# A change to a kernel

A Trainium2 kernel in raw Bass. Each change is traced through the code before it is run; then its result is given, and at the end why.

## The inputs

From the reference program:

~~~python
D_MODEL = 1024
BATCH = 1
SEQ = 1024
DEPTH = 2
DEC_BATCH = 8
DEC_SEQ = 16
PAST_LEN = 128
CHUNK = 64
N_A_LAYERS = DEPTH // 2
N_B_LAYERS = DEPTH - N_A_LAYERS
RET_HEADS = 4
RET_DK = D_MODEL // RET_HEADS
RET_DV = 2 * RET_DK
RET_QK_W = RET_HEADS * RET_DK
RET_VW = RET_HEADS * RET_DV
RET_IN = 2 * RET_QK_W + 2 * RET_VW
ROPE_BASE = 10000.0
FOX_HEADS = 8
FOX_KV_HEADS = 4
FOX_GROUP = FOX_HEADS // FOX_KV_HEADS
FOX_DH = 128
FOX_W = FOX_HEADS * FOX_DH
FOX_IN = 2 * FOX_W
KV_W = FOX_KV_HEADS * FOX_DH
KV_OUT = 2 * KV_W + FOX_HEADS
Q_BLOCK = 128
EPS = 1e-6
kernel_name = 'yoco_retention_fox_streaming_step'
F32 = jnp.float32
_drawn_inputs = setup_inputs
def setup_inputs(seed: int = 0) -> dict:
    key = jax.random.key(seed)
    ks = jax.random.split(key, 32)
    D = D_MODEL
    nrm = jax.random.normal
    s_d = D ** -0.5
    return {
        'x_prompt': nrm(ks[0], (BATCH, SEQ, D), F32),
        'x_sample': nrm(ks[1], (DEC_BATCH, DEC_SEQ, D), F32),
        'state_ret': 0.05 * nrm(ks[2], (N_A_LAYERS, DEC_BATCH, RET_HEADS, RET_DK, RET_DV), F32),
        'cache_k': nrm(ks[3], (DEC_BATCH, PAST_LEN, FOX_KV_HEADS, FOX_DH), F32),
        'cache_v': nrm(ks[4], (DEC_BATCH, PAST_LEN, FOX_KV_HEADS, FOX_DH), F32),
        'cache_logf': jax.nn.log_sigmoid(2.0 + nrm(ks[5], (DEC_BATCH, PAST_LEN, FOX_HEADS), F32)),
        'c_prompt': nrm(ks[6], (BATCH, D), F32),
        'c_sample': nrm(ks[7], (DEC_BATCH, D), F32),
        'a_norm_g': 1.0 + 0.02 * nrm(ks[8], (N_A_LAYERS, D), F32),
        'a_ada_w': 0.5 * s_d * nrm(ks[9], (N_A_LAYERS, D, 3 * D), F32),
        'a_ada_b': 0.02 * nrm(ks[10], (N_A_LAYERS, 3 * D), F32),
        'a_w_in': s_d * nrm(ks[11], (N_A_LAYERS, D, RET_IN), F32),
        'a_gn_g': 1.0 + 0.02 * nrm(ks[12], (N_A_LAYERS, RET_VW), F32),
        'a_w_out': (RET_VW ** -0.5) * nrm(ks[13], (N_A_LAYERS, RET_VW, D), F32),
        'kv_norm_g': 1.0 + 0.02 * nrm(ks[14], (D,), F32),
        'kv_ada_w': 0.5 * s_d * nrm(ks[15], (D, 2 * D), F32),
        'kv_ada_b': 0.02 * nrm(ks[16], (2 * D,), F32),
        'kv_w': s_d * nrm(ks[17], (D, KV_OUT), F32),
        'kv_fb': 2.0 + 0.1 * nrm(ks[18], (FOX_HEADS,), F32),
        'k_norm_g': 1.0 + 0.02 * nrm(ks[19], (FOX_DH,), F32),
        'b_norm_g': 1.0 + 0.02 * nrm(ks[20], (N_B_LAYERS, D), F32),
        'b_ada_w': 0.5 * s_d * nrm(ks[21], (N_B_LAYERS, D, 3 * D), F32),
        'b_ada_b': 0.02 * nrm(ks[22], (N_B_LAYERS, 3 * D), F32),
        'b_w_in': s_d * nrm(ks[23], (N_B_LAYERS, D, FOX_IN), F32),
        'b_q_norm_g': 1.0 + 0.02 * nrm(ks[24], (N_B_LAYERS, FOX_DH), F32),
        'b_w_out': (FOX_W ** -0.5) * nrm(ks[25], (N_B_LAYERS, FOX_W, D), F32),
    }
def setup_inputs(seed=0):
    import zlib
    import numpy as np
    out = dict(_drawn_inputs(seed))
    spreads = {}
    factors = {'cache_logf': 6.835,
     'a_gn_g': 8.0,
     'kv_norm_g': 2.98,
     'k_norm_g': 2.89,
     'b_norm_g': 8.0,
     'b_ada_b': 7.695,
     'b_q_norm_g': 8.0}
    for name, (base, spread) in spreads.items():
        noise = np.random.default_rng([zlib.crc32(name.encode()), seed]).standard_normal(out[name].shape)
        drawn = base * np.exp(spread * noise) if base else spread * noise
        out[name] = __import__('jax').numpy.asarray(drawn.astype(out[name].dtype))
    for name, factor in factors.items():
        out[name] = (out[name] * factor).astype(out[name].dtype)
    return out
~~~

## The kernel

This version passes the check below. Parts that the changes do not touch are left out, as marked.

~~~python
from contextlib import ExitStack, contextmanager
import numpy as np
import concourse.bass as bass
from concourse import mybir
F32 = mybir.dt.float32
F32R = mybir.dt.float32r
ALU = mybir.AluOpType
ACT = mybir.ActivationFunctionType
AX = mybir.AxisListType
P = 128
D = 1024
SEQ = 1024
DEC_BATCH, DEC_SEQ, PAST = 8, 16, 128
TOKENS = SEQ + DEC_BATCH * DEC_SEQ
TILES = TOKENS // P
PT = SEQ // P
RH, DK, DV = 4, 256, 512
VW = RH * DV
FH, KVH, DH = 8, 4, 128
KT = D // P
CW = 512
SUBS = 4
KS = KT // SUBS
NB3 = 384
# ... lines 25 to 27 left out
BR = 32
ROOM = 14976
AT_NF, AT_CK, AT_CKT, AT_NFS, AT_Q = 0, 1024, 5120, 6144, 8192
AT_LATE, AT_V, AT_K, AT_MASK = 9216, 11776, 14336, 14848
def tables():
    f = np.float32
    pos = np.concatenate([np.arange(SEQ), PAST + np.tile(np.arange(DEC_SEQ), DEC_BATCH)]).astype(f)
    half = DK // 2
# ... lines 36 to 64 left out
class Program:
    def __init__(self, nc, ctx, dram, table):
        self.nc, self.ctx, self.dram, self.table = nc, ctx, dram, table
        self.raw = self.sb("w_raw", [P, 2, KS, CW])
        with ExitStack() as below:
            below.enter_context(nc.sbuf_tensor("below_w", [P, KT * CW], F32))
            ada_0 = below.enter_context(nc.sbuf_tensor("ada_w0", [P, KT, CW], F32))
            below.enter_context(nc.sbuf_tensor("between_w", [P, KT * CW], F32))
# ... lines 73 to 78 left out
        self.hi_done = self.sem("w_hi_done")
        self.ident = self.sb("ident", [P, P])
# ... lines 81 to 83 left out
        self.cT = self.sb("cT", [P, KT, BR])
        self.mod_a = [self.sb(f"mod_a{m}", [P, KT, DEC_BATCH + 1]) for m in range(3)]
        self.mod_b = [self.sb(f"mod_b{m}", [P, KT, DEC_BATCH + 1]) for m in range(3)]
    def sb(self, name, shape, dt=F32):
        return self.ctx.enter_context(self.nc.sbuf_tensor(name, shape, dt))
    def sem(self, name):
        return self.ctx.enter_context(self.nc.semaphore(name))
# ... lines 91 to 130 left out
def split_hi(pr, act, chunk, slot, sub, gain=None):
    act.wait_ge(pr.raw_landed[sub % 2], chunk * (SUBS // 2) * 32 + (sub // 2 + 1) * 32)
    if gain is None:
        act.copy(pr.w_hi[:, slot, sub * KS:(sub + 1) * KS, :], pr.raw[:, sub % 2]).then_inc(pr.hi_done, 1)
        return
    for i in range(KS):
        k = sub * KS + i
        ins = act.activation(pr.w_hi[:, slot, k, :], pr.raw[:, sub % 2, i], ACT.Copy, scale=gain[:, k:k + 1])
    ins.then_inc(pr.hi_done, 1)
def split_lo(pr, dve, chunk, slot, sub, gain=None):
    dve.wait_ge(pr.hi_done, chunk * SUBS + sub + 1)
    if gain is None:
        dve.tensor_tensor(pr.w_lo[:, slot, sub * KS:(sub + 1) * KS, :], pr.raw[:, sub % 2],
                          pr.w_hi[:, slot, sub * KS:(sub + 1) * KS, :].bitcast(F32), ALU.subtract).then_inc(pr.raw_split, 1)
# ... lines 145 to 147 left out
        ins = dve.scalar_tensor_tensor(pr.w_lo[:, slot, k, :], pr.raw[:, sub % 2, i], gain[:, k:k + 1],
                                       pr.w_hi[:, slot, k, :].bitcast(F32), ALU.mult, ALU.subtract)
# ... lines 150 to 158 left out
def intake(pr, room, x_rows, weights, after):
    nc, dr = pr.nc, pr.dram
    ROT, RT = 4, 12
    CHUNKS = 8
    AHEAD = 4
    BLOCK = 2 * P
    hT_hi, hT_lo = pr.hT_hi, pr.hT_lo
    def tiles_of(c):
# ... lines 167 to 180 stand in the diff
        return t // 2 if t % 2 and t < 2 * SUBS else None
    with ExitStack() as ctx:
        sb = lambda n, s, dt=F32: ctx.enter_context(nc.sbuf_tensor(f"in_{n}", s, dt))
        ps = lambda n, s: ctx.enter_context(nc.psum_tensor(f"in_{n}", s, F32))
        sem = lambda n: pr.sem("in_" + n)
        x = room[:, 0:TILES * D]
        xv = x.rearrange("p (t d) -> p t d", t=TILES)
        xs, ht = (room[:, o:o + 2 * TOKENS].rearrange("p (a c) -> p a c", a=2) for o in (TILES * D, TILES * D + 2 * TOKENS))
        off = [0]
        def part_of_x(n):
            off[0] += n
            assert off[0] <= TILES * D
            return x[:, off[0] - n:off[0]]
# ... lines 194 to 210 stand in the diff
        ada_rows = view(room, TILES * D + 4 * TOKENS, CW)
        fold = view(room, TILES * D + 4 * TOKENS + CW, BR)
        stat = sb("stat", [P, 3, TILES])
# ... lines 214 to 227 stand in the diff
        stored = [sem(f"stored{s}") for s in range(4)]
        side_landed = [sem(f"side_landed{e}") for e in range(2)]
        side_tab, side_c_ready, side_used, rows_read = sem("side_tab"), sem("side_c_ready"), sem("side_used"), sem("rows_read")
        side_turned, side_mod, gate_stored = sem("side_turned"), sem("side_mod"), sem("gate_stored")
        VALUES = TILES * (CHUNKS - ROT)
# ... lines 233 to 242 left out
        def _(sp):
            def side_load(q):
                for e in range(2):
# ... lines 246 to 250 left out
                    for h, (w, c0) in enumerate(halves):
                        sp.dma_start(side_w[e][:, 2 * h:2 * h + 2], w[k * P:(k + 1) * P, c0:c0 + 2 * CW].rearrange("p (j c) -> p j c", j=2)).then_inc(side_landed[e], 16)
            def ada_block(m):
                if m >= 2:
                    sp.wait_ge(*summed[m - 2])
                for e in range(2):
                    rows = slice(4 * e * P, 4 * (e + 1) * P)
                    for h in range(2):
# ... lines 259 to 264 stand in the diff
            sp.dma_start(c_rows[0:DEC_BATCH], dr["c_sample"]).then_inc(c_in, 16)
# ... lines 266 to 284 stand in the diff
                sp.dma_start(side_bias[rows, 0, :], dr[f"{m}_ada_b"][0:1, 4 * CW:6 * CW].rearrange("o (j c) -> (o j) c", c=CW)).then_inc(side_tab, 16)
            for r, m in ((1, "kv"), (2, "b")):
                sp.dma_start(side_bias[:, r, :], dr[f"{m}_ada_b"][0:1, 0:4 * CW].rearrange("o (j c) -> (o j) c", c=CW)).then_inc(side_tab, 16)
            for c in range(CHUNKS):
                for t in range(tiles_of(c)):
# ... lines 290 to 299 left out
        def _(pool):
            pool.wait_ge(*cleared)
            for h in range(2):
                src = dr["a_ada_b"][0:1, h * D:(h + 1) * D].rearrange("o (m c) -> o m c", m=4)
# ... lines 304 to 310 stand in the diff
                for m, g in ((1, "kv_norm_g"), (2, "b_norm_g")):
                    pool.dma_start(pr.norm_g[:, m, :], dr[g].rearrange("a (k p) -> p (a k)", p=P)).then_inc(bias_in, 16)
                pool.dma_start(pr.gn_g[:, :, :], dr["a_gn_g"].rearrange("a (n k p) -> p (a n) k", p=P, k=KT)).then_inc(bias_in, 16)
            for sub in range(2, SUBS):
                split_lo(pr, pool, 0, 0, sub)
            for c in range(CHUNKS):
# ... lines 317 to 323 stand in the diff
                        place = slice(t * P, (t + 1) * P), slice((c - ROT) * CW, (c - ROT + 1) * CW)
                        pool.wait_ge(evac, tile_no(c, t) + 1)
                        pool.dma_start(dr["v_hi"][place], ost[:, s, :]).then_inc(stored[s], 16)
                        pool.wait_ge(*low_done(TILES * (c - ROT) + t))
                        pool.dma_start(dr["v_lo"][place], ost[:, s + 1, :]).then_inc(stored[s + 1], 16)
                    if (c, t) == gates_at:
                        pool.wait_ge(rows_read, 1)
                        for j in range(4):
                            dst = dr["gate"][j // 2, :, (j % 2) * CW:(j % 2 + 1) * CW].rearrange("b (a c) -> b a c", a=4)
                            pool.dma_start(dst, side_rows[0][BR * j:BR * j + DEC_BATCH + 1]).then_inc(gate_stored, 16)
            pr.qk_stored = [(stored[s], 16 * (RT // 4)) for s in range(4)]
            pr.v_stored = [[(stored[s], 16 * (RT + (TILES * (h + 1) + 1 - s // 2) // 2)) for s in range(4)] for h in range(RH)]
            pr.intake_stored = pr.v_stored[-1]
            pr.intake_gates = [(gate_stored, 64)]
            pr.intake_free = [(side_used, 2 * len(slots)), (side_turned, 2), (side_mod, 2), (evac, tile_no(CHUNKS - 1, TILES - 1) + 1), low_done(VALUES - 1)]
        @block.scalar
        def _(act):
# ... lines 341 to 367 stand in the diff
                    s, use = slot_of(c, t)
                    at = (c, t + 2)
                    if at in slot_at:
                        q = slot_at[at]
# ... lines 372 to 383 stand in the diff
                            act.wait_ge(*low_done(m - 2))
                        dst = ost[:, s, :] if t == PT else ost[:, s, :].bitcast(F32R)
                        act.copy(dst, ps_o[:, bank(c, t), :]).then_inc(evac, 1)
                    i = split_at(c, t)
                    if i is not None:
                        split_hi(pr, act, c + 1, (c + 1) % 2, i)
        @block.tensor
        def _(pe):
            def ada(m):
                pe.wait_ge(ada_in[m % 2], 64 * (m // 2 + 1))
                if m:
                    pe.wait_ge(*mods_out[m - 1])
                for e in range(2):
                    for j in range(4):
                        ins = pe.matmul(ps_side[BR * j:BR * (j + 1), :], pr.cT[:, 4 * e + j, :], pr.ada[m % 2][:, 4 * e + j, :],
                                        start=e == 0, stop=e == 1, tile_position=(0, BR * j), skip_group_check=True)
                ins.then_inc(ada_done, 1)
            def fold_rows(m):
                pe.wait_ge(*rows_out[m])
# ... lines 403 to 420 stand in the diff
                                        start=k + m == 0, stop=k == KT - 1 and m == 2)
                else:
                    for m, (h, w) in enumerate(((hT_hi, pr.w_hi), (hT_hi, pr.w_lo), (hT_lo, pr.w_hi))):
                        ins = pe.matmul(ps_o[:, bank(c, t), :], h[:, k, t * P:(t + 1) * P], w[:, s, k, :],
                                        start=k + m == 0, stop=k == KT - 1 and m == 2)
                if k == KT - 1:
                    ins.then_inc(out_done, 1)
            def side_steps(q):
                r = q // 4
# ... lines 430 to 436 stand in the diff
                        pe.matmul(ps_side[BR * j:BR * (j + 1), :], sel_bias[:, j, :], side_bias[:, r, :],
                                  start=True, stop=True, tile_position=(0, BR * j), skip_group_check=True)
                pe.wait_ge(side_c_ready, q + 1)
                for e in range(2):
                    pe.wait_ge(side_landed[e], 32 * q + 32)
                    for j in range(4):
                        ins = pe.matmul(ps_side[BR * j:BR * (j + 1), :], side_c[:, q % 2, e, :], side_w[e][:, j, :],
                                        start=False, stop=True, tile_position=(0, BR * j), skip_group_check=True)
                    ins.then_inc(side_used, 1)
            def side_end(r):
                pe.wait_ge(rows_read, r + 1)
                if r == 2:
                    pe.wait_ge(side_mod, 1)
# ... lines 450 to 459 stand in the diff
                ins = pe.transpose(ps_t[:, 2, k * BR:(k + 1) * BR], c_silu[:, k * P:(k + 1) * P], pr.ident[0:BR, 0:BR])
            ins.then_inc(ada_done, 1)
            pe.wait_ge(*cT_ready)
# ... lines 463 to 484 stand in the diff
                            pe.wait_ge(*low_done(n - RT * ROT - 3))
                    for k in range(KT):
# ... lines 487 to 489 left out
                    if (c, t) in end_at:
                        side_end(end_at[c, t])
        @block.vector
        def _(dve):
            def scaled_rows(g):
                part = slice(3 * g, 3 * g + 3)
                dve.wait_ge(*squared[g])
                dve.tensor_scalar(stat[:, 1, part], stat[:, 0, part], 1.0 / D, EPS, ALU.mult, ALU.add).then_inc(prepared, 1)
                dve.wait_ge(*root_of[g])
                dve.reciprocal(pr.rstd[:, part], stat[:, 2, part]).then_inc(prepared, 1)
                dve.wait_ge(*inverted[g])
                for t in range(3 * g, 3 * g + 3):
                    dve.tensor_scalar(xv[:, t], xv[:, t], pr.rstd[:, t:t + 1], None, ALU.mult).then_inc(prepared, 1)
            def rows(m):
# ... lines 504 to 506 left out
                dve.tensor_tensor(ada_rows, ps_side, ada_bias[:, m, :], ALU.add).then_inc(prepared, 1)
            def mods(m):
                dve.wait_ge(*folded[m])
                new = ps_side[:, 0:4 * BR].rearrange("p (a b) -> p a b", a=4)[:, :, 0:DEC_BATCH + 1]
                dve.tensor_copy(pr.mod_b[0][:, 2 * m:2 * m + 2, :], new[:, 0:2])
# ... lines 512 to 533 stand in the diff
            dve.wait_ge(*c_turned)
# ... lines 535 to 551 stand in the diff
            chain = Chain(dve, own)
            for c in range(CHUNKS):
                for t in range(tiles_of(c)):
                    i = split_at(c, t)
# ... lines 556 to 562 stand in the diff
                        x1, x2 = stage[:, s1, 0:NB3], stage[:, s2, 0:NB3]
                        co, si = cs[:, 0, n * NB3:(n + 1) * NB3], cs[:, 1, n * NB3:(n + 1) * NB3]
                        a, b = tmp[:, 0, 0:NB3], tmp[:, 1, 0:NB3]
# ... lines 566 to 568 left out
                        if m > 1:
                            dve.wait_ge(rotated, m - 1)
                        chain.link(dve.tensor_tensor(a, x1, co, ALU.mult))
                        chain.link(dve.tensor_tensor(b, x2, si, ALU.mult))
                        dve.tensor_tensor(ost[:, s1, 0:NB3], a, b, ALU.subtract).then_inc(rotated, 1)
                        dve.wait_ge(rotated, m)
                        chain.link(dve.tensor_tensor(a, x2, co, ALU.mult))
                        chain.link(dve.tensor_tensor(b, x1, si, ALU.mult))
                        dve.tensor_tensor(ost[:, s2, 0:NB3], a, b, ALU.add).then_inc(rotated, 1)
                    if c >= ROT:
                        (s, use), m = slot_of(c, t), TILES * (c - ROT) + t
                        dve.wait_ge(evac, tile_no(c, t) + 1)
                        dve.wait_ge(stored[s + 1], 16 * use)
                        dve.tensor_tensor(ost[:, s + 1, :].bitcast(F32R), ps_o[:, bank(c, t), :], ost[:, s, :], ALU.subtract).then_inc(rotated, 1)
                    if (c, t) in rows_at:
                        r = rows_at[c, t]
                        dve.wait_ge(side_used, 8 * (r + 1))
                        if r:
                            dve.wait_ge(rotated, RT * ROT)
                        dve.tensor_copy(side_rows[r], quarter(ps_side)).then_inc(rows_read, 1)
                    if (c, t) in end_at:
                        r = end_at[c, t]
                        dve.wait_ge(side_turned, r)
                        modulation(pr, dve, r, ps_t[:, 2, :]).then_inc(side_mod, 1)
                    if c and i is not None:
                        split_lo(pr, dve, c + 1, (c + 1) % 2, i)
def trunk(pr, room, x_rows, weights, after):
    nc, dr = pr.nc, pr.dram
# ... lines 597 to 603 left out
    hT_hi, hT_lo = pr.hT_hi, pr.hT_lo
# ... lines 605 to 608 left out
    with ExitStack() as ctx:
        sb = lambda n, s, dt=F32: ctx.enter_context(nc.sbuf_tensor(f"trunk_{n}", s, dt))
# ... lines 611 to 622 left out
        gate = at(9216, 2, D)
# ... lines 624 to 628 left out
        part = lambda o, n: pr.parts[:, o:o + n]
# ... lines 630 to 652 left out
        stat = sb("stat", [P, 3, T])
# ... lines 654 to 657 left out
        ps = ctx.enter_context(nc.psum_tensor("trunk_ps", [P, 8, 512], F32))
        PS_S, PS_O, PS_U, PS_STR, PS_T = 2, 3, 4, 6, 7
        STRIP = [(3, PS_S), (0, PS_U), (1, PS_U + 1), (2, PS_T)]
        ps_t = ps[:, 4:8, :].rearrange("p (a b) c -> p a b c", a=2)
# ... lines 662 to 676 left out
        x_in = [sem(f"x_in{i}") for i in range(4)]
        gate_in = [sem(f"gate_in{i}") for i in range(2)]
        tab_in, wf_in = sem("tab_in"), sem("wf_in")
        turned, hi_done, h_ready, scaled, shifted = sem("turned"), sem("hi_done"), sem("h_ready"), sem("scaled"), sem("shifted")
        xs_ready = sem("xs_ready")
        out_done, evac_dve, evac_act = sem("out_done"), sem("evac_dve"), sem("evac_act")
        added, squared, var, root, recip = sem("added"), sem("squared"), sem("var"), sem("root"), sem("recip")
# ... lines 684 to 705 left out
        pr.tail_in = pr.sem("tail_in")
# ... lines 707 to 925 left out
        def _(pe):
# ... lines 927 to 976 left out
            def strips(h, q):
# ... lines 978 to 991 left out
                for j, bank in STRIP:
                    part = slice(BR * j, BR * (j + 1))
# ... lines 994 to 1003 left out
            def turn(i):
                s = i // T
                if s == 0:
                    pe.wait_ge(o_in[i % 2], 16 * (i // 2 + 1))
                else:
                    pe.wait_ge(xs_ready, i - T + 1)
                if i >= 2:
                    if (i - 2) // T < 1:
                        pe.wait_ge(h_ready, i - 1)
                    else:
                        pe.wait_ge(scaled, i - 2 - T + 1)
                if s == 2 and i % T < 2:
                    pe.wait_ge(f_own, 3)
                if i < 2:
                    pe.wait_ge(strip_new, 16 * RH)
                    pe.wait_ge(half_ready, 2 * T)
                    pe.wait_ge(o_scaled, T * RH)
                for k in range(KT):
                    ins = pe.transpose(ps_t[:, i % 2, k // 4, (k % 4) * P:(k % 4 + 1) * P], rows[:, i % 2, k * P:(k + 1) * P], pr.ident[:, :])
                ins.then_inc(turned, 1)
# ... lines 1024 to 1112 left out
        def _(act):
# ... lines 1114 to 1116 left out
            def high(i):
                tok = slice((i % T) * P, (i % T + 1) * P)
                if i < T:
                    act.wait_ge(turned, i + 1)
                    act.copy(hT_hi[:, :, tok], k_of(i % 2)).then_inc(hi_done, 1)
                else:
                    act.wait_ge(shifted, i - T + 1)
                    act.copy(hT_hi[:, :, tok], z[:, :, :]).then_inc(hi_done, 1)
            def scaled_rows(i):
                t = i % T
                act.wait_ge(turned, i - 1)
                act.activation(rows[:, i % 2], x1[:, t], ACT.Copy, scale=stat[:, 2, t:t + 1]).then_inc(xs_ready, 1)
# ... lines 1129 to 1198 left out
        def _(pool):
            def shift(i):
                t, mod = i % T, i // T
                B = pr.mod_b[mod]
# ... lines 1203 to 1295 left out
        def _(dve):
# ... lines 1297 to 1351 left out
            def half_low(t, half):
                dve.wait_ge(half_hi, 2 * t + half + 1)
                part = slice(4 * half, 4 * half + 4)
                tok = slice(t * P, (t + 1) * P)
                dve.tensor_tensor(hT_lo[:, part, tok], ps[:, PS_T, :].rearrange("p (k c) -> p k c", c=P), hT_hi[:, part, tok].bitcast(F32), ALU.subtract).then_inc(half_ready, 1)
            def low(i):
                tok = slice((i % T) * P, (i % T + 1) * P)
                dve.wait_ge(hi_done, i + 1)
                src = k_of(i % 2) if i < T else z[:, :, :]
                dve.tensor_tensor(hT_lo[:, :, tok], src, hT_hi[:, :, tok].bitcast(F32), ALU.subtract).then_inc(h_ready, 1)
            def scale(i):
                t, mod = i % T, i // T
                A = pr.mod_a[mod]
# ... lines 1365 to 1411 left out
            for n in range(M0, N):
# ... lines 1413 to 1434 left out
                if j == NG + 3:
                    dve.wait_ge(squared, T + t + 1)
                    dve.tensor_scalar(stat[:, 0, t:t + 1], half_sums[:, 1, t:t + 1], half_sums[:, 0, t:t + 1], EPS, ALU.add, ALU.add).then_inc(var, 1)
                    dve.wait_ge(root, t + 1)
                    dve.reciprocal(stat[:, 2, t:t + 1], stat[:, 1, t:t + 1]).then_inc(recip, 1)
                if kinds[j] == "norm":
# ... lines 1441 to 1444 left out
                    dve.tensor_reduce(small[:, m % 2, 0, :], tmp[:, :].rearrange("p (h c) -> p h c", h=4), AX.X, ALU.add).then_inc(sums, 1)
                    dve.wait_ge(sums, m + 1)
                    dve.tensor_scalar(small[:, m % 2, 1, :], small[:, m % 2, 0, :], 1.0 / DH, EPS, ALU.mult, ALU.add).then_inc(head_var, 1)
# ... lines 1448 to 1454 left out
                    dve.tensor_tensor(os, ps[:, n % 4, :].rearrange("p (h c) -> p h c", h=4), r_, ALU.mult).then_inc(normed, 1)
# ... lines 1456 to 1458 left out
                    if which:
                        dve.scalar_tensor_tensor(os, os, DH ** -0.5, gb, ALU.mult, ALU.mult).then_inc(posted, 1)
                    else:
                        dve.tensor_tensor(os, os, gb, ALU.mult).then_inc(posted, 1)
                if j == D0 and t == 2:
                    dve.wait_ge(decay_in, 16 * 6)
                    dve.wait_ge(ones_set, 1)
                    dve.tensor_tensor_scan(neg_cum, ones, logf_rows[:, 0:SEQ], 0.0, ALU.mult, ALU.subtract).then_inc(summed[0], 1)
# ... lines 1467 to 1470 left out
                if j == D0 and t == 5:
                    dve.wait_ge(*new_done)
                    dve.tensor_scalar(decay_n, ps[0:FH, 6, 0:P], -1.0, None, ALU.mult).then_inc(new_out[0], 1)
# ... lines 1474 to 1484 left out
                if j == NG + 2 and t == 0:
                    dve.wait_ge(wf_split, 1)
                    dve.tensor_tensor(wf_parts[:, 2 * BR + KT * FH:2 * BR + 2 * KT * FH], wf[:, :], wf_parts[:, 2 * BR:2 * BR + KT * FH].bitcast(F32), ALU.subtract).then_inc(wf_split, 1)
def tail(pr, room):
    nc, dr = pr.nc, pr.dram
    S = PT
# ... lines 1491 to 1517 left out
    with ExitStack() as ctx:
        sb = lambda n, s, dt=F32: ctx.enter_context(nc.sbuf_tensor(f"tail_{n}", s, dt))
# ... lines 1520 to 1529 left out
        gate = view(room, AT_LATE + CW + D, D)
# ... lines 1531 to 1541 left out
        gate_s = sb("gate_s", [P, D])
        oT_hi, oT_lo = sb("oT_hi", [P, FH, P], F32R), sb("oT_lo", [P, FH, P], F32R)
        mx = sb("mx", [P, 3, 3])
        ps = ctx.enter_context(nc.psum_tensor("tail_ps", [P, 8, 512], F32))
# ... lines 1546 to 1553 left out
        gate_in, y_last = sem("gate_in"), sem("y_last")
# ... lines 1555 to 1569 left out
        def _(sp):
# ... lines 1571 to 1603 left out
                sp.wait_ge(sem_, count)
            load_gates(0)
# ... lines 1606 to 1616 stand in the diff
                            load_decay(order[s + 1])
                    if s and i in (1, 3):
# ... lines 1619 to 1630 left out
        def _(pe):
# ... lines 1632 to 1636 left out
            def turn(key):
                what, a, x = key
                bank = bank_of(key)
                if what == "q":
                    pe.wait_ge(*((pr.tail_in, pr.tail_n) if a == 0 else (q_in, 16 * a)))
                    src = [q[:, 4 * x + y] for y in range(4)]
                elif what == "k":
                    if a:
                        pe.wait_ge(k_in, 16 * a)
                    src = [k[:, y] for y in range(4)]
                elif what == "c":
                    src = [ck[:, a // 2, 4 * (a % 2) + y] for y in range(4)]
                elif what == "g":
                    pe.wait_ge(g_in[0], 16)
                    src = [g[:, 0, 4 * a + y] for y in range(4)]
                else:
                    pe.wait_ge(o_out, FH * (a - 1) + 4 * x + 4)
                    src = [o[:, 4 * x + y] for y in range(4)]
                for y in range(4):
                    ins = pe.transpose(ps[:, bank, y * P:(y + 1) * P], src[y], pr.ident[:, :])
                ins.then_inc(o_turned if what == "o" else x_turned, 1)
# ... lines 1658 to 1747 left out
        def _(act):
# ... lines 1749 to 1768 left out
            def high(s, x):
                e = s - 1
                if e:
                    act.wait_ge(end_done, 2 * e)
                part = oT_hi[:, 4 * x:4 * x + 4, :].rearrange("p a b -> p (a b)")
                if e == 0:
                    act.wait_ge(z_done, 2 * x + 2)
                    act.copy(part, tmp).then_inc(o_hi, 1)
                else:
                    act.wait_ge(o_turned, 2 * e + x + 1)
                    act.copy(part, ps[:, TURN + place["o", s, x] % 2, :]).then_inc(o_hi, 1)
            def exp(u):
                act.wait_ge(negm, u + 1)
                w = s_sb[:, u % 2, 0:blocks[u] * P]
                act.activation(w, w, ACT.Exp, bias=mx[:, u % 3, 0:1], scale=-1.0, accum_out=mx[:, u % 3, 1:2]).then_inc(p_done, 1)
# ... lines 1784 to 1807 left out
        def _(pool):
            for e in range(STEPS - 1):
                for c in range(2):
                    half = x1[:, c * CW:(c + 1) * CW]
# ... lines 1812 to 1817 left out
        def _(dve):
            def softmax(u):
# ... lines 1820 to 1822 left out
                low = mx[:, u % 3, 0:1]
# ... lines 1824 to 1874 left out
            def low_part(s, x):
                e = s - 1
                flat = lambda a: a[:, 4 * x:4 * x + 4, :].rearrange("p a b -> p (a b)")
# ... lines 1878 to 1911 left out
            for c in range(2):
                end_out_of(STEPS - 1, c, 0 if c else END)
                half = x1[:, c * CW:(c + 1) * CW]
# ... lines 1915 to 1917 left out
def build(nc, dram, table):
    with ExitStack() as ctx:
        pr = Program(nc, ctx, dram, table)
        dr = dram
        def x_rows(t):
            return dr["x_prompt"][t * P:(t + 1) * P, :] if t < PT else dr["x_sample"]
# ... lines 1924 to 1932 left out
        with ExitStack() as under:
            under.enter_context(nc.sbuf_tensor("under_room", [P, 4096], F32))
            pr.parts = under.enter_context(nc.sbuf_tensor("parts", [P, 4 * DV + 2 * DK + 2 * P], F32R))
        room = acts.enter_context(nc.sbuf_tensor("room", [P, ROOM], F32))
        with nc.Block() as pr.block:
            hidden = ExitStack()
            pr.hT_hi = hidden.enter_context(nc.sbuf_tensor("hT_hi", [P, KT, TOKENS], F32R))
            pr.hT_lo = hidden.enter_context(nc.sbuf_tensor("hT_lo", [P, KT, TOKENS], F32R))
# ... lines 1941 to 1985 left out
~~~

## The check

Each version is built for the chip and then run in the instruction-level simulator with its race detector on. The run must end, and the outputs must be finite and agree with the reference within bounds. A version can fail by a data race, a semaphore race, a deadlock, NaN or inf, wrong values, a read of memory that it has not written, or a refusal by the build. The simulator fills memory that was never written with NaN and refuses most reads of bytes that still belong to an earlier tile.

## Change 1, to the kernel above

~~~diff
--- before.py
+++ after.py
@@ -167,14 +167,18 @@
         return RT if c < ROT else TILES
     def tile_no(c, t):
         return RT * c + t if c < ROT else RT * ROT + TILES * (c - ROT) + t
+    def where(c, t):
+        return (t % 4 // 2, t // 4, t % 2) if c == 0 else (t // 6, t % 6 // 2, t % 2)
     def bank(c, t):
+        if c == 0 and t in (2 * AHEAD, 2 * AHEAD + 1):
+            return AHEAD + (t - 2 * AHEAD)
         return t % 4 if c < ROT else t % 3
     slots = [(0, 8), (1, 3), (1, 9), (2, 3), (2, 9), (3, 3), (3, 9), (4, 2), (4, 6), (5, 2), (5, 6), (6, 3)]
     slot_at = {at: q for q, at in enumerate(slots)}
     rows_at = {(c, t + 1): q // 4 for q, (c, t) in enumerate(slots) if q % 4 == 3}
     end_at = {(5, 0): 1, (6, 6): 2}
     gates_at = (4, 4)
-    early = [0, 1, 3, 4]
+    early = [2, 3, 4, 5]
     def split_at(c, t):
         if c == 0:
             return early.index(t) if t in early else None
@@ -194,17 +198,17 @@
         stage = part_of_x(4 * CW).rearrange("p (s c) -> p s c", s=4)
         ost = part_of_x(4 * CW).rearrange("p (s c) -> p s c", s=4)
         tmp = part_of_x(2 * CW).rearrange("p (s c) -> p s c", s=2)
-        cs_flat = part_of_x(2 * TOKENS)
-        cs = cs_flat.rearrange("p (s c) -> p s c", s=2)
+        spare = part_of_x(2 * TOKENS)
+        cs = xs
         side_bias = part_of_x(3 * CW)[0:4].rearrange("p (r c) -> p r c", r=3)
         sel_bias = part_of_x(4 * BR)[0:4].rearrange("p (j b) -> p j b", j=4)
         side_c = part_of_x(4 * BR).rearrange("p (s e b) -> p s e b", s=2, e=2)
-        side_w = [xs[:, :, :].rearrange("p a c -> p (a c)")[:, 0:4 * CW].rearrange("p (j c) -> p j c", j=4),
+        side_w = [spare[:, 0:4 * CW].rearrange("p (j c) -> p j c", j=4),
                   ht[:, :, :].rearrange("p a c -> p (a c)")[:, 0:4 * CW].rearrange("p (j c) -> p j c", j=4)]
         quarter = lambda a: a.rearrange("p (a c) -> p a c", a=4)
         side_rows = [stage[:, :, NB3:CW], quarter(tmp[:, 0, :]), quarter(tmp[:, 1, :])]
-        ps_t = ps("ps_t", [P, 3, 512])
-        ps_o = ps("ps_o", [P, 5, 512])
+        ps_o = ps("ps_o", [P, 8, 512])
+        ps_t = ps_o[:, 5:8, :]
         ps_side = ps_o[:, 4, :]
         ada_bias = xs[:, :, :].rearrange("p a c -> p (a c)")[:, 0:4 * CW].rearrange("p (m c) -> p m c", m=4)
         c_rows, c_silu = ht[0:BR, 0, 0:D], ht[0:BR, 1, 0:D]
@@ -214,14 +218,15 @@
         c_in, bias_in = sem("c_in"), sem("bias_in")
         x_in, ada_in = [sem(f"x_in{i}") for i in range(3)], [sem(f"ada_in{i}") for i in range(2)]
         rooted, ada_done, prepared = sem("rooted"), sem("ada_done"), sem("prepared")
-        square_of = [(rooted, n) for n in (2, 3, 4, 5, 7, 8, 9, 11, 12)]
+        square_of = [(rooted, n) for n in (2, 3, 4, 6, 7, 8, 10, 11, 12)]
         c_ready, squared = (rooted, 1), [(rooted, n) for n in (4, 8, 12)]
-        root_of = [(rooted, n) for n in (6, 10, 13)]
+        root_of = [(rooted, n) for n in (5, 9, 13)]
         c_turned = (ada_done, 1)
         summed, folded = [(ada_done, 2 * m + 2) for m in range(4)], [(ada_done, 2 * m + 3) for m in range(4)]
-        c_cleared, cleared, cT_ready, x_scaled = (prepared, 1), (prepared, 2), (prepared, 3), (prepared, 20)
-        meant, inverted = [(prepared, 5 * g + 6) for g in range(3)], [(prepared, 5 * g + 7) for g in range(3)]
-        rows_out, mods_out = [(prepared, n) for n in (4, 21, 23, 25)], [(prepared, n) for n in (5, 22, 24, 26)]
+        c_cleared, cleared, cT_ready = [(prepared, n) for n in (1, 2, 3)]
+        rows_out, mods_out = [(prepared, n) for n in (4, 11, 13, 15)], [(prepared, n) for n in (5, 12, 14, 16)]
+        meant, inverted, x_scaled = [(prepared, n) for n in (6, 17, 22)], [(prepared, n) for n in (7, 18, 23)], [(prepared, n) for n in (10, 21, 26)]
+        spans = [slice(0, 3 * P), slice(3 * P, TOKENS)]
         turned, ht_ready, hi_done, h_ready = sem("turned"), sem("ht_ready"), sem("hi_done"), sem("h_ready")
         samples_done, tab_landed = sem("samples_done"), sem("tab_landed")
         out_done, evac, rotated, own = sem("out_done"), sem("evac"), sem("rotated"), sem("own")
@@ -259,6 +264,9 @@
                         cols = slice(h * D + m * BLOCK, h * D + (m + 1) * BLOCK)
                         sp.dma_start(pr.ada[m % 2][:, 4 * e:4 * e + 4, h * BLOCK:(h + 1) * BLOCK],
                                      dr["a_ada_w"][rows, cols].rearrange("(k p) c -> p k c", p=P)).then_inc(ada_in[m % 2], 16)
+            def x_group(g):
+                for t in range(3 * g, 3 * g + 3):
+                    sp.dma_start(xv[:, t], x_rows(t)).then_inc(x_in[g], 16)
             chunks = weights + [after]
             ada_block(0)
             sp.wait_ge(*c_cleared)
@@ -266,19 +274,21 @@
             sp.dma_start(c_rows[DEC_BATCH:DEC_BATCH + 1], dr["c_prompt"]).then_inc(c_in, 16)
             sp.dma_start(pr.ident[:, :], pr.table["ident"]).then_inc(c_in, 16)
             sp.dma_start(fold, pr.table["fold"]).then_inc(c_in, 16)
-            for t in range(TILES):
-                sp.dma_start(xv[:, t], x_rows(t)).then_inc(x_in[t // 3], 16)
+            x_group(0)
             load_sub(pr, sp, chunks[0], 0, 0)
             load_sub(pr, sp, chunks[0], 0, 1)
             ada_block(1)
             ada_block(2)
+            x_group(1)
             load_sub(pr, sp, chunks[0], 0, 2)
             ada_block(3)
             load_sub(pr, sp, chunks[0], 0, 3)
+            x_group(2)
             load_parts(pr, sp, chunks[1], 1, 0)
-            sp.wait_ge(h_ready, KT)
+            sp.wait_ge(*rows_out[3])
             sp.dma_start(cs[:, 0], pr.table["cos"]).then_inc(tab_landed, 16)
             sp.dma_start(cs[:, 1], pr.table["sin"]).then_inc(tab_landed, 16)
+            sp.wait_ge(h_ready, 2 * KT)
             side_load(0)
             sp.dma_start(sel_bias[:, :, :], pr.table["sel_bias"].rearrange("p (j b) -> p j b", j=4)).then_inc(side_tab, 16)
             for m, rows in (("a", slice(0, 2)), ("b", slice(2, 4))):
@@ -304,7 +314,7 @@
                 pool.dma_start(ada_bias[0:DEC_BATCH + 1, :, h * BLOCK:(h + 1) * BLOCK], src.to_broadcast([DEC_BATCH + 1, 4, BLOCK])).then_inc(bias_in, 16)
             with nc.allow_non_contiguous_dma(reason="channel gains, once"):
                 pool.dma_start(pr.norm_g[:, 0, :], dr["a_norm_g"].rearrange("a (k p) -> p (a k)", p=P)).then_inc(bias_in, 16)
-            pool.wait_ge(*x_scaled)
+            pool.wait_ge(*x_scaled[0])
             for sub in range(2):
                 split_lo(pr, pool, 0, 0, sub)
             with nc.allow_non_contiguous_dma(reason="channel gains, once"):
@@ -317,7 +327,7 @@
                 for t in range(tiles_of(c)):
                     s, n = slot_of(c, t)
                     if c < ROT:
-                        part, col, half = t // 6, t % 6 // 2, t % 2
+                        part, col, half = where(c, t)
                         pool.wait_ge(rotated, 2 * (tile_no(c, t) // 2) + half + 1)
                         pool.dma_start(dr["qkT"][c * 4 + part * 2 + half, :, col * NB3:(col + 1) * NB3], ost[:, s, 0:NB3]).then_inc(stored[s], 16)
                     else:
@@ -341,27 +351,42 @@
             def squares(t):
                 if t % 3 == 0:
                     act.wait_ge(x_in[t // 3], 48)
-                if t >= 2:
-                    act.wait_ge(*square_of[t - 2])
-                act.activation(ps_o[:, 2 * (t % 2):2 * (t % 2) + 2, :], xv[:, t].rearrange("p (a c) -> p a c", a=2), ACT.Square, accum_out=stat[:, 0, t:t + 1]).then_inc(rooted, 1)
+                if t:
+                    act.wait_ge(*square_of[t - 1])
+                act.activation(ps_t[:, 1:3, :], xv[:, t].rearrange("p (a c) -> p a c", a=2), ACT.Square, accum_out=stat[:, 0, t:t + 1]).then_inc(rooted, 1)
             def root(g):
                 act.wait_ge(*meant[g])
                 act.activation(stat[:, 2, 3 * g:3 * g + 3], stat[:, 1, 3 * g:3 * g + 3], ACT.Sqrt).then_inc(rooted, 1)
             act.wait_ge(c_in, 64)
             act.activation(c_silu, c_rows, ACT.Silu).then_inc(rooted, 1)
-            for t in range(TILES):
+            def high(s, d):
+                act.wait_ge(ht_ready, KT * s + d + 1)
+                act.copy(hT_hi[:, d, spans[s]], ht[:, d % 2, spans[s]]).then_inc(hi_done, 1)
+            def evacuate(n):
+                act.wait_ge(out_done, n + 1)
+                act.copy(stage[:, n, 0:NB3], ps_o[:, n, 0:NB3]).then_inc(evac, 1)
+            for t in range(3):
                 squares(t)
-                if t in (3, 6):
-                    root(t // 3 - 1)
-            root(2)
+            root(0)
             for sub in range(2):
                 split_hi(pr, act, 0, 0, sub)
             for d in range(KT):
-                act.wait_ge(ht_ready, d + 1)
-                act.copy(hT_hi[:, d, :], ht[:, d % 2, :]).then_inc(hi_done, 1)
-                if d in (2, 4):
-                    split_hi(pr, act, 0, 0, 1 + d // 2)
-            act.wait_ge(h_ready, KT)
+                high(0, d)
+                if d in (3, 5):
+                    g = (d - 1) // 2
+                    split_hi(pr, act, 0, 0, 1 + g)
+                    squares(3 * g)
+                    squares(3 * g + 1)
+                if d in (4, 6):
+                    g = (d - 2) // 2
+                    squares(3 * g + 2)
+                    root(g)
+            high(1, 0)
+            for n in range(AHEAD):
+                evacuate(n)
+            for d in range(1, KT):
+                high(1, d)
+            act.wait_ge(h_ready, 2 * KT)
             for c in range(CHUNKS):
                 for t in range(tiles_of(c)):
                     n = tile_no(c, t)
@@ -372,12 +397,12 @@
                         if q >= 2:
                             act.wait_ge(side_used, 2 * (q - 1))
                         act.copy(side_c[:, q % 2, :, :], pr.cT[:, 2 * (q % 4):2 * (q % 4) + 2, :]).then_inc(side_c_ready, 1)
-                    act.wait_ge(out_done, n + 1)
-                    if c < ROT:
-                        if n >= 4:
-                            act.wait_ge(rotated, 2 * ((n - 4) // 2) + 2)
+                    if n >= AHEAD:
+                        act.wait_ge(out_done, n + 1)
+                    if c < ROT and n >= AHEAD:
+                        act.wait_ge(rotated, 2 * ((n - 4) // 2) + 2)
                         act.copy(stage[:, s, 0:NB3], ps_o[:, bank(c, t), 0:NB3]).then_inc(evac, 1)
-                    else:
+                    elif c >= ROT:
                         m = TILES * (c - ROT) + t
                         act.wait_ge(stored[s], 16 * use)
                         if m >= 2:
@@ -403,18 +428,19 @@
                 for a in range(4):
                     ins = pe.matmul(ps_side[:, a * BR:(a + 1) * BR], ada_rows[:, a * P:(a + 1) * P], fold, start=True, stop=True, skip_group_check=True)
                 ins.then_inc(ada_done, 1)
-            def turn(d):
+            def turn(s, d):
                 if d == 0:
-                    pe.wait_ge(*x_scaled)
-                else:
-                    pe.wait_ge(ht_ready, d)
-                for t in range(TILES):
-                    ins = pe.transpose(ps_t[:, t // 4, (t % 4) * P:(t % 4 + 1) * P], xv[:, t, d * P:(d + 1) * P], pr.ident[:, :])
+                    for g in ((0,), (1, 2))[s]:
+                        pe.wait_ge(*x_scaled[g])
+                if s + d:
+                    pe.wait_ge(ht_ready, KT * s + d)
+                for i in range((3, 6)[s]):
+                    ins = pe.transpose(ps_t[:, i // 4, (i % 4) * P:(i % 4 + 1) * P], xv[:, 3 * s + i, d * P:(d + 1) * P], pr.ident[:, :])
                 ins.then_inc(turned, 1)
             def products(c, t, k):
                 s = c % 2
                 if c < ROT:
-                    part, n, half = t // 6, t % 6 // 2, t % 2
+                    part, n, half = where(c, t)
                     w0 = part * DK + half * P
                     for m, (w, h) in enumerate(((pr.w_hi, hT_hi), (pr.w_hi, hT_lo), (pr.w_lo, hT_hi))):
                         ins = pe.matmul(ps_o[:, bank(c, t), 0:NB3], w[:, s, k, w0:w0 + P], h[:, k, n * NB3:(n + 1) * NB3],
@@ -430,7 +456,7 @@
                 if q % 4 == 0:
                     if r == 0:
                         pe.wait_ge(side_tab, 5 * 16)
-                        pe.wait_ge(*mods_out[3])
+                        pe.wait_ge(evac, 2 * AHEAD + 1)
                     else:
                         pe.wait_ge(rows_read, r)
                     for j in range(4):
@@ -450,10 +476,12 @@
                 for a in range(4):
                     ins = pe.transpose(ps_t[:, 2, a * P:(a + 1) * P], side_rows[r][:, a, :], pr.ident[:, :])
                 ins.then_inc(side_turned, 1)
-            def step(d):
-                pe.wait_ge(h_ready, d + 1)
+            def step(s, d):
+                pe.wait_ge(h_ready, KT * s + d + 1)
                 pe.wait_ge(pr.raw_split, d // KS + 1 + 2)
-                for t in range(AHEAD):
+                for t in range(AHEAD * s, AHEAD * (s + 1)):
+                    if s and d == 0:
+                        pe.wait_ge(evac, t - AHEAD + 1)
                     products(0, t, d)
             pe.wait_ge(*c_ready)
             for k in range(KT):
@@ -463,22 +491,28 @@
             ada(0)
             fold_rows(0)
             for m in range(4):
-                turn(2 * m)
+                turn(0, 2 * m)
                 if m:
-                    step(2 * m - 1)
-                turn(2 * m + 1)
+                    step(0, 2 * m - 1)
+                turn(0, 2 * m + 1)
                 if m < 3:
                     ada(m + 1)
-                step(2 * m)
+                step(0, 2 * m)
                 if m < 3:
                     fold_rows(m + 1)
-            step(KT - 1)
+            turn(1, 0)
+            step(0, KT - 1)
+            for d in range(KT):
+                if d + 1 < KT:
+                    turn(1, d + 1)
+                step(1, d)
             for c in range(CHUNKS):
                 pe.wait_ge(pr.raw_split, SUBS * c + SUBS + 2)
-                for t in range(AHEAD if c == 0 else 0, tiles_of(c)):
+                for t in range(2 * AHEAD if c == 0 else 0, tiles_of(c)):
                     n = tile_no(c, t)
                     if c < ROT:
-                        pe.wait_ge(evac, n - 3)
+                        if n > 2 * AHEAD + 1:
+                            pe.wait_ge(evac, n - 3)
                     else:
                         pe.wait_ge(evac, n - 2)
                         if n - RT * ROT >= 3:
@@ -512,22 +546,26 @@
                 for e in range(2):
                     ins = dve.tensor_scalar(pr.mod_a[0][:, 2 * m + e, :], new[:, 2 + e], 1.0, pr.norm_g[:, 0, 2 * m + e:2 * m + e + 1], ALU.add, ALU.mult)
                 ins.then_inc(prepared, 1)
-            def modulated(d):
+            def modulated(s, d):
                 z = ht[:, d % 2, :]
-                dve.wait_ge(turned, d + 1)
+                dve.wait_ge(turned, KT * s + d + 1)
                 dve.wait_ge(*mods_out[d // 2])
-                if d >= 2:
-                    dve.wait_ge(h_ready, d - 1)
+                if KT * s + d >= 2:
+                    dve.wait_ge(h_ready, KT * s + d - 1)
                 A, B = pr.mod_a[0], pr.mod_b[0]
+                flat = ps_t.rearrange("p a c -> p (a c)")
+                if s == 0:
+                    dve.tensor_scalar(z[:, spans[0]], flat[:, 0:3 * P], A[:, d, DEC_BATCH:], B[:, d, DEC_BATCH:], ALU.mult, ALU.add).then_inc(ht_ready, 1)
+                    return
                 smp = z[:, SEQ:TOKENS].rearrange("p (b s) -> p b s", b=DEC_BATCH)
                 per = [m[:, d, 0:DEC_BATCH].rearrange("p (b o) -> p b o", o=1).to_broadcast([P, DEC_BATCH, DEC_SEQ]) for m in (A, B)]
-                dve.tensor_tensor(smp, ps_t[:, 2, 0:P].rearrange("p (b s) -> p b s", b=DEC_BATCH), per[0], ALU.mult).then_inc(samples_done, 1)
-                dve.tensor_scalar(z[:, 0:SEQ].rearrange("p (a c) -> p a c", a=2), ps_t[:, 0:2, :], A[:, d, DEC_BATCH:], B[:, d, DEC_BATCH:], ALU.mult, ALU.add)
+                dve.tensor_tensor(smp, flat[:, 5 * P:6 * P].rearrange("p (b s) -> p b s", b=DEC_BATCH), per[0], ALU.mult).then_inc(samples_done, 1)
+                dve.tensor_scalar(z[:, 3 * P:SEQ], flat[:, 0:5 * P], A[:, d, DEC_BATCH:], B[:, d, DEC_BATCH:], ALU.mult, ALU.add)
                 dve.wait_ge(samples_done, d + 1)
                 dve.tensor_tensor(smp, smp, per[1], ALU.add).then_inc(ht_ready, 1)
-            def low(d):
-                dve.wait_ge(hi_done, d + 1)
-                dve.tensor_tensor(hT_lo[:, d, :], ht[:, d % 2, :], hT_hi[:, d, :].bitcast(F32), ALU.subtract).then_inc(h_ready, 1)
+            def low(s, d):
+                dve.wait_ge(hi_done, KT * s + d + 1)
+                dve.tensor_tensor(hT_lo[:, d, spans[s]], ht[:, d % 2, spans[s]], hT_hi[:, d, spans[s]].bitcast(F32), ALU.subtract).then_inc(h_ready, 1)
             dve.sem_inc(pr.raw_split, 2)
             dve.memset(c_rows, 0.0).then_inc(prepared, 1)
             dve.memset(ada_bias, 0.0).then_inc(prepared, 1)
@@ -535,17 +573,23 @@
             dve.tensor_copy(pr.cT[:, :, :], ps_t[:, 2, 0:KT * BR].rearrange("p (k b) -> p k b", k=KT)).then_inc(prepared, 1)
             rows(0)
             mods(0)
-            for g in range(3):
-                scaled_rows(g)
+            scaled_rows(0)
             for m in range(4):
-                modulated(2 * m)
-                low(2 * m)
-                modulated(2 * m + 1)
+                modulated(0, 2 * m)
+                low(0, 2 * m)
+                modulated(0, 2 * m + 1)
                 if m < 3:
                     rows(m + 1)
-                low(2 * m + 1)
+                low(0, 2 * m + 1)
                 if m < 3:
                     mods(m + 1)
+                if m in (2, 3):
+                    scaled_rows(m - 1)
+            modulated(1, 0)
+            for d in range(KT):
+                low(1, d)
+                if d + 1 < KT:
+                    modulated(1, d + 1)
             dve.wait_ge(pr.raw_split, SUBS + 2)
             dve.wait_ge(bias_in, 6 * 16)
             dve.wait_ge(tab_landed, 32)
@@ -556,7 +600,7 @@
                     if c == 0 and i is not None:
                         split_lo(pr, dve, c + 1, (c + 1) % 2, i)
                     if c < ROT and t % 2:
-                        n = t % 6 // 2
+                        n = where(c, t)[1]
                         m = tile_no(c, t)
                         dve.wait_ge(evac, m + 1)
                         (s1, u1), (s2, u2) = slot_of(c, t - 1), slot_of(c, t)
@@ -1606,11 +1650,12 @@
             load_gates(1)
             for sub in range(2, SUBS):
                 load_sub(pr, sp, pr.last_weight, C0 + 1, sub)
-            for b in range(DEC_BATCH):
-                sp.dma_start(gate_s[DEC_SEQ * b:DEC_SEQ * (b + 1), :], dr["gate"][1, b:b + 1, :].to_broadcast([DEC_SEQ, D])).then_inc(gate_in, 16)
-            sp.dma_start(gate[:, :], dr["gate"][1, DEC_BATCH:, :].to_broadcast([P, D])).then_inc(gate_in, 16)
             for s in range(STEPS):
                 for i in range(FH):
+                    if s == 0 and i == 6:
+                        for b in range(DEC_BATCH):
+                            sp.dma_start(gate_s[DEC_SEQ * b:DEC_SEQ * (b + 1), :], dr["gate"][1, b:b + 1, :].to_broadcast([DEC_SEQ, D])).then_inc(gate_in, 16)
+                        sp.dma_start(gate[:, :], dr["gate"][1, DEC_BATCH:, :].to_broadcast([P, D])).then_inc(gate_in, 16)
                     if i == (2 if s == 0 else 0) and s + 1 < STEPS:
                         load_values(order[s + 1])
                         if s:
~~~

### Trace

**1. Hunks in order.**
- Helpers: adds `where(c, t)`, gives `bank` 4 and 5 to tiles 8 and 9 of chunk 0, and sets `early` to 2..5.
- Views: `cs` becomes `xs`. `side_w[0]` moves to `spare` inside x. PSUM becomes one `ps_o` of 8 banks, with `ps_t = ps_o[:, 5:8, :]` and `ps_side` as bank 4.
- Semaphores: renumbers `rooted` and `prepared`, and adds `spans` (0:384 and 384:TOKENS).
- SP: x loads go in three groups; the cos/sin loads wait on `rows_out[3]`; `side_load(0)` waits for `h_ready` 16.
- Pool: waits on `x_scaled[0]` and uses `where`.
- ACT: `squares` writes `ps_t[:, 1:3, :]`. `high` runs in two spans, and four tiles are evacuated early.
- PE: `turn` and `step` take a span, and chunk 0 starts at tile 8.
- DVE: `modulated` and `low` take a span, with `scaled_rows` spread out.
- Tail: the gate loads move to s=0, i=6.

**2. Signal counts.**
`rooted`: silu 1, squares 0..2 give 2, 3, 4, root 5, squares 3..5 give 6, 7, 8, root 9, squares 6..8 give 10, 11, 12, root 13. These match `square_of`, `squared` and `root_of`.

`prepared`: the two memsets 1 and 2, cT 3, rows/mods 4 and 5, `scaled_rows(0)` 6..10, the three further rows/mods pairs 11..16, `scaled_rows(1)` 17..21, `scaled_rows(2)` 22..26. These match the new lists.

**3. Is there a cycle in the prologue?**
At m=2 the DVE runs `scaled_rows(1)` and needs `rooted` 8. ACT reaches that after `high(0, 4)`, which needs only `ht_ready` 5, already issued. ACT `root(1)` needs `prepared` 17, the first step of that same `scaled_rows(1)`. Group 2 repeats the pattern one pair later.

PE's `turn(1, 0)` needs `prepared` 21 and 26 and `ht_ready` 8, none of which needs `step(0, 7)`. ACT's `evacuate(0)` follows `high(1, 0)`, whose `ht_ready` 9 follows `turned` 9. PE then does `step(0, 7)`. No cycle shows on the printed lines.

**4. Do the new bank assignments stay apart?**
`turn(0, d)` writes three tiles, i//4 = 0, so bank 5. `turn(1, d)` writes six, banks 5 and 6. `step` uses banks 0..3, and `step(1, 0)` waits `evac` t-3: 1 for t=4, 4 for t=7.

Tile 8 takes bank 4. The last DVE read there is `mods(3)` at `prepared` 16, and PE has already waited for 26. Tile 9 takes bank 5, last read by `modulated(1, 7)`, which precedes `h_ready` 16, awaited in `step(1, 7)`. Tile 10 (bank 2) waits `evac` 7, so tile 6 is out.

The later squares (3..8) write banks 6 and 7 while PE writes bank 5. `turn(1, 0)` first touches bank 6 after `x_scaled[2]`, which follows all squares. These are ordered.

**5. What of the first squares and bank 7?**
`ps_t[:, 1:3, :]` is banks 6 and 7, and one square of 1024 elements fills both on 128 partitions. The condition vector also uses bank 7. PE runs `pe.transpose(ps_t[:, 2, k * BR:(k + 1) * BR], c_silu...` for eight k, columns 0..255. The DVE then runs `dve.tensor_copy(pr.cT[:, :, :], ps_t[:, 2, 0:KT * BR]...` after `c_turned`.

Is `squares(0)` held back until that copy? Its waits are `act.wait_ge(x_in[t // 3], 48)` and, under `if t:`, a wait on ACT's own previous square. For t=0 only the x loads remain. Before it ACT waits `c_in` 64 and issues the Silu.

Could `x_in[0]` carry the order? SP issues `ada_block(0)` (no wait for m<2), then `sp.wait_ge(*c_cleared)`, which is `prepared` 1, the memset of `c_rows`, then the c loads and `x_group(0)`. Nothing there follows the transposes or the cT copy at `prepared` 3.

Could PE's side carry it? `pe.wait_ge(*c_ready)` is `rooted` 1, the Silu, so the transposes come after Silu, and `squares(0)` comes after Silu as well. Neither waits for the other. `squares(1)` and `squares(2)` add only `rooted` 2 and 3. ACT first waits on a later DVE event at `root(0)`, with `meant[0]` = 6, after all three squares.

The old squares wrote `ps_o` banks 0..3, while `ps_t` was a separate tensor, so the old code had no such overlap. The move created it.

**6. What that overlap means.**
ACT's write to bank 7 is unordered both with PE's writes and with the DVE's read. If the squares land between the transposes and the copy, cT holds squares of x. If both accesses run together, the bank is shared by two engines; the Trainium skill's PSUM page says an access by two engines to one bank and quadrant at once is a collision. Late arrival of x could hide the wrong values on a given run, but nothing orders the accesses.

**7. Remaining places.**
- `ada_bias` lies in `xs`; the cos/sin loads wait for `prepared` 15, its last read in `rows(3)`. Closed.
- Early evacuation writes `stage`, the first 2048 columns of x, tiles 0 and 1. Their last read is `turn(0, 7)`, ahead of `step(0, 7)` in PE order, whose matmuls complete in program order. Closed by the `out_done` wait.
- `spare` holds x tiles read up to `turn(1, 7)`; `h_ready` 16 covers it.
- `side_steps` waits `evac` 9, the evacuation of tile 8, before writing bank 4. The call lines are left out.
- Tail gates: they are issued later in SP order; the consumers are partly left out.

**8. Forecast.**
The counts and the later bank handovers hold. The fault met first is bank 7: `squares(0..2)` against the cT transposes and their copy, on every schedule unordered. The race detector should report a data race; wrong cT values are a possible consequence only.

Verdict before the run: it fails with a data race (chance of passing: 6 in 100).

### Result

The version failed with a data race.

~~~text
PsumBankConflict: PSUM bank conflict (core 0): Activation WRITE(in_ps_o) and the earlier PE WRITE(in_ps_o) both use PSUM bank 7, partitions 0-31, and nothing orders them: the earlier instruction is PE instruction #8 and engine Activation is only synchronized with PE instructions through #0.
Prior Instruction I-972 :  PE Matmult out=[dt.float32@in_ps_o_set+3808:[[4096, 128], [1, 32]]] in=[dt.float32@ident_set:[[128, 32], [1, 32]], dt.float32@room_set+13568:[[14976, 32], [1, 128]]] start_tensor_calc=True stop_tensor_calc=True is_transpose=True tile_size=(32, 128) tile_position=(0, 0)  update:S[in_ada_done]++1
Current Instruction I-528 : ACT Activation wait:S[in_x_in0]>=48 out=[dt.float32@in_ps_o_set+3072:[[4096, 128], [1, 1024]], dt.float32@in_stat_set:[[27, 128], [1, 1]]] in=[dt.float32@room_set:[[14976, 128], [1, 1024]], 0, 1, 0] func=ActivationFunctionType.Square  update:S[in_rooted]++1
~~~

## Trying a fix

Step 5 found this fault. Activation I-528 is `squares(0)`, waiting only `in_x_in0` 48; PE I-972 is the last `c_silu` transpose, instruction #8, in bank 7. `squares(0)` needs `cT_ready`, `prepared` 3, which also protects the DVE copy and covers squares 1 and 2.

~~~diff
--- before.py
+++ after.py
@@ -366,4 +366,5 @@
                 act.wait_ge(out_done, n + 1)
                 act.copy(stage[:, n, 0:NB3], ps_o[:, n, 0:NB3]).then_inc(evac, 1)
+            act.wait_ge(*cT_ready)
             for t in range(3):
                 squares(t)
~~~

`cT_ready` follows the copy, which follows all eight transposes through `ada_done` 1, so both accesses to bank 7 come before the squares. The Silu that starts this chain is issued before the new wait, so no cycle arises, and no signal count changes. The later handovers of banks 4 to 6 recount cleanly. What remains is a second fault behind the first, mainly in left-out lines around `side_steps` and the moved tail gate loads. Chance of passing: 80 in 100.

The patched version deadlocked.

~~~text
DeadlockException: Deadlock detected!
simulate(): machine quiescent with 18 timeline(s) still parked — deadlock:
  core 0 I-100: parked on SemWait { wait: SyncWait { sync_type: semaphore, id: 102, ant_name: Some("raw_split"), wait_mode: sem_ge_imm, wait_value: Some(6), wait_reg: None }, receive_overhead_ns: 0 }
  core 0 I-1133: parked on SemWait { wait: SyncWait { sync_type: semaphore, id: 117, ant_name: Some("in_h_ready"), wait_mode: sem_ge_imm, wait_value: Some(6), wait_reg: None }, receive_overhead_ns: 12 }
  core 0 I-277: parked on SemWait { wait: SyncWait { sync_type: semaphore, id: 103, ant_name: Some("w_hi_done"), wait_mode: sem_ge_imm, wait_value: Some(4), wait_reg: None }, receive_overhead_ns: 35 }
  core 0 I-279: parked on DeviceAcquire { device: Engine { engine: Pool, component: WAIT_STAGE }, role: OTHER, parts: DeviceParts { mask: 65535, mode: 0 } }
[cut]
~~~

### A second try, on top of the first

The bank conflict is gone, and a deadlock that it hid now shows; step 3 misjudged this order. I-1133 waits `in_h_ready` 6, which fits `step(0, 5)` and needs `low(0, 5)` and so `high(0, 5)`. ACT reaches `high(0, 5)` only after `root(1)` at d=4, but `root(1)` waits `prepared` 17, which `scaled_rows(1)` gives after `low(0, 5)` and `mods(3)`. That is a cycle. I-277 waits `w_hi_done` 4, the `split_hi` of sub 3 that ACT never reaches; I-100 waits `raw_split` 6, which comes after it. The list is cut. `root(2)` at d=6 makes the same slip: `prepared` 22 follows `low(0, 7)`, which needs `high(0, 7)`. Each root must follow the last `high` that its DVE step needs, and keep its place among the `rooted` counts.

~~~diff
--- before.py
+++ after.py
@@ -374,4 +374,6 @@
             for d in range(KT):
                 high(0, d)
+                if d in (5, 7):
+                    root((d - 3) // 2)
                 if d in (3, 5):
                     g = (d - 1) // 2
@@ -382,5 +384,4 @@
                     g = (d - 2) // 2
                     squares(3 * g + 2)
-                    root(g)
             high(1, 0)
             for n in range(AHEAD):
~~~

`root(1)` now follows `high(0, 5)` and precedes `squares(6)`, so `rooted` still gives 8, 9, 10. `root(2)` follows `high(0, 7)` and `squares(8)`, so it stays 13. DVE can finish `low(0, 5)` or `low(0, 7)` and raise `prepared` 17 or 22 before either root needs it, while PE needs no later ACT step. The main risk left is another hidden fault after the prologue: the left-out side calls, or the tail's moved gate loads. Chance of passing: 77 in 100.

The patched version passed the check.

The pass confirms both orders, `squares(0)` behind `cT_ready` and each root behind the `high` that feeds its DVE step; the patched version was not run on a chip. The patch cures both faults and gives up overlap of the first squares with the cT transposes. Bank 5, which no square writes, could take those transposes instead. The deadlock could also be removed on the other side: DVE could compute each group's mean before the `low` that waits for the `high` behind that root, with the `prepared` counts renumbered.

## Why change 1 failed

The rule of the first fault is in the message and on the Trainium skill's PSUM page: two engines may not use one bank and quadrant at once. Separate tensors kept these accesses apart before. A chip would be exposed to a collision error with wrong or dropped data, and to overwriting cT's source before its copy. The second rule: an in-order engine cannot wait for a signal that depends on work queued behind that wait.

The trace in hindsight. The forecast was right, and step 5 decided it.

Step 3 is false: "No cycle shows on the printed lines". Both root waits closed a cycle, since the steps it calls the first of each `scaled_rows` stand on DVE behind a `low` whose `high` ACT had queued after the root. The first try's run met this deadlock once the race was gone. Its forecast looked for a second fault mainly in left-out lines, but this one stood on printed lines. The patched version lacks it: `root(1)` follows `high(0, 5)`, and `root(2)` follows `high(0, 7)`.

In step 7 the `side_steps` call and the gate consumers rested on left-out lines; the last run found no fault there.

To carry over. When a scratch output moves into a PSUM view that other engines already use, list each engine's accesses to those banks and find the wait that orders them. When work is spread between in-order loops, check each wait against everything queued ahead of its signal on the other engine.
